# A change to a kernel

A Trainium2 kernel in raw Bass. Each change is traced through the code before it is run; then its result is given, and at the end why.

## The inputs

From the reference program:

~~~python
D_MODEL = 2048
BATCH = 1
SEQ = 256
DEPTH = 2
N_A = DEPTH // 2
N_B = DEPTH - N_A
EXPAND = 2
D_INNER = EXPAND * D_MODEL
SSM_HEAD_DIM = 64
N_SSM_HEADS = D_INNER // SSM_HEAD_DIM
D_STATE = 128
N_GROUPS = 8
HEADS_PER_GROUP = N_SSM_HEADS // N_GROUPS
CONV_W = 4
CONV_DIM = D_INNER + 2 * N_GROUPS * D_STATE
IN_DIM = D_INNER + CONV_DIM + N_SSM_HEADS
CHUNK = 128
DIFF_HEAD_DIM = 64
N_DIFF_HEADS = D_MODEL // (2 * DIFF_HEAD_DIM)
Q_BLOCK = 128
NUM_BUCKETS = 32
MAX_DISTANCE = 128
D_FF = 4 * D_MODEL
NORM_EPS = 1e-6
kernel_name = "yoco_mamba2_diffattn_block"
~~~

The reference program's inputs, by name, type and shape:

~~~text
x: float32 [1, 256, 2048]
a_in_proj: float32 [1, 2048, 10304]
a_conv_w: float32 [1, 4, 6144]
a_conv_b: float32 [1, 6144]
a_dt_bias: float32 [1, 64]
a_A_log: float32 [1, 64]
a_D: float32 [1, 64]
a_gate_norm_w: float32 [1, 4096]
a_out_proj: float32 [1, 4096, 2048]
kv_norm_w: float32 [2048]
w_k: float32 [2048, 2048]
w_v: float32 [2048, 2048]
rel_bias: float32 [32, 16]
b_w_q: float32 [1, 2048, 2048]
b_lambda_q1: float32 [1, 64]
b_lambda_k1: float32 [1, 64]
b_lambda_q2: float32 [1, 64]
b_lambda_k2: float32 [1, 64]
b_subln_w: float32 [1, 128]
b_out_proj: float32 [1, 2048, 2048]
norm_pre_mix: float32 [2, 2048]
norm_post_mix: float32 [2, 2048]
norm_pre_mlp: float32 [2, 2048]
norm_post_mlp: float32 [2, 2048]
mlp_w1: float32 [2, 2048, 8192]
mlp_w2: float32 [2, 8192, 2048]
~~~

## The kernel

This version passes the check below. Parts that the changes do not touch are left out, as marked.

~~~python
from contextlib import ExitStack
import numpy as np
import concourse.bass as bass
from concourse import mybir
F32 = mybir.dt.float32
F32R = mybir.dt.float32r
I32 = mybir.dt.int32
BF16 = mybir.dt.bfloat16
ALU = mybir.AluOpType
ACT = mybir.ActivationFunctionType
AX = mybir.AxisListType.X
P = 128
D = 2048
S = 256
MT = S // P
DI = 2 * D
G = 8
R = 8
PD = 64
NS = 128
NH = G * R
TAPS = 4
XBC0 = DI
B0 = XBC0 + DI
C0 = B0 + G * NS
DT0 = C0 + G * NS
HEADS = 16
HG = 4
QG = HEADS // HG
DH = 64
FF = 4 * D
BLK = 512
KT = D // P
NT = D // BLK
PIECES = 4
BUCKETS = 32
MAX_DISTANCE = 128
LAMBDA_INIT = 0.8 - 0.6 * float(np.exp(-0.3))
MASKED = -1.0e30
LEAD = 4
SLAB = 1024
SMALL_LOADS = 9
RING = 4
UNIT = 512
# ... lines 45 to 50 stand in the diff
SPREAD_BANK = (None, 6, 2, 6)
AWAKE_BANK = 2
END_TURNED = ((1, 1024, 1536), (2, 1536, 1792))
END_PARTS = ((0, 0, 0, 512), (0, 1, 0, 512), (0, 2, 0, 512), (0, 3, 0, 512),
             (1, 0, 0, 512), (1, 1, 0, 512), (1, 2, 0, 512), (1, 3, 0, 256), (1, 3, 256, 512))
END_PART_BANKS = (0, 1, 2, 3, 4, 5, 6, 7, 0)
END_AWAKE = 14
X_PIECES = ((0, 256), (256, 512), (512, 1024), (1024, 1536), (1536, 2048))
X_PIECE = (0, 1, 2, 2, 3, 3, 4, 4)
H_PIECES = ((0, 128), (128, 256), (256, 512), (512, 1024), (1024, 1536), (1536, 2048))
H_PIECE = ((0, 1), (2, 2), (3, 3), (3, 3), (4, 4), (4, 4), (5, 5), (5, 5))
LAST_PARTS = ((0, 0, 512), (1, 0, 256), (1, 256, 512))
AWAKE, FIRST_AWAKE = 24, (10, 13, 4)
H_STEPS = MT * len(H_PIECES)
Y_SUMS = MT * NT + 1
SEED_BITS, SEED_SLOPE, SEED_PLUS = 0x5F1FFFF9, 0.703952253, 2.38924456
CUBIC = 0.375 ** 0.5
def bucket_bounds():
    exact = BUCKETS // 2
    n = np.arange(S)
    large = exact + (np.log(np.maximum(n, 1).astype(np.float32) / exact)
                     / np.float32(np.log(MAX_DISTANCE / exact)) * (BUCKETS - exact)).astype(np.int32)
# ... lines 73 to 85 stand in the diff
        self.n = number
        self.raw, self.split = n % RING, n % LEAD
        self.used = number + 1
        self.arrived = 16 * (n // RING + 1)
class Phase:
    def __init__(self, slabs, blocks, before, per_block=1):
        self.slabs, self.blocks, self.per_block, self.next = slabs, blocks, per_block, None
        self.first = self.block0 = self.ready0 = 0
        if before:
            before.next = self
            self.first = before.first + before.slabs
            self.block0 = before.block0 + before.blocks
            self.ready0 = before.ready0 + before.blocks * before.per_block
    def slab(self, k, t=0, per=0):
        if per == 0 and k >= self.slabs:
            return self.next.slab(k - self.slabs) if self.next else None
        assert per % LEAD == 0 and per % RING == 0
        n = self.first + k
        slab = Slab(n, n + t * per)
        slab.arrived += t * (16 * per // RING)
        return slab
    def features(self, b):
        return self.ready0 + self.per_block * (b + 1)
def shift_ahead(order, k):
    return SHIFT.get(order[k + LEAD][0], 0) if k + LEAD < len(order) else 0
def above(value, floor=0):
    return not isinstance(value, int) or value > floor
def is_last(g, blocks=QG):
    return isinstance(g, int) and g == blocks - 1
class Tally:
    def __init__(self, engine, sem):
        self.engine, self.sem, self.base, self.k, self.at = engine, sem, 0, 0, 0
    def mark(self, ins):
        ins.then_inc(self.sem, 1)
        self.k += 1
    def wait(self, back=0):
        self.engine.wait_ge(self.sem, self.at + self.k - back)
    def enter(self, t, per):
        self.base, self.k = self.base + self.k, 0
        self.at = self.base + t * per
    def leave(self, trips, per):
        assert self.k == per, f"{self.k} marks in the loop body, not {per}"
        self.base, self.k = self.base + per * trips, 0
        self.at = self.base
def column_bcast(ap, n):
    return ap.unsqueeze(2).to_broadcast([ap.shape[0], ap.shape[1], n])
def piece(n):
    return slice(n * D // PIECES, (n + 1) * D // PIECES)
def build(nc, w, out):
    mix = Phase(1 + 20 + 7 * 28 + 8, G, None)
    mlp0 = Phase(8 + 7 * 32 + 24, FF // BLK, mix)
    att = Phase(4 * 24 + 4 * 8, QG, mlp0, per_block=HG)
    mlp1 = Phase(8 + 7 * 32 + 24, FF // BLK, att)
    END_K = 248
    FIRST_HELD = mlp1.first + 244
    END_SPLITS = {0: (244, 245), 1: (246,), 2: (247,), 3: (248,), 4: (249, 250), 5: (251,), 6: (252, 253), 7: (254, 255)}
    in_proj, out_proj = w["a_in_proj"][0], w["a_out_proj"][0]
    w_q, w_k, w_v, o_proj = w["b_w_q"][0], w["w_k"], w["w_v"], w["b_out_proj"][0]
    def units(*names):
        return [(n, i) for n, c in names for i in range(c)]
    MIX_FIRST = units(("xs", 5)) + units(("dt", 1)) + units(("xs", 8))[5:] + units(("bc", 4), ("z", 8))
    FIRST_TURNS = {0: (0, 1), 3: (4, 5), 4: (6, 7)}
    MIX_BODY = units(("xs", 8), ("bc", 4), ("acc", 8), ("z", 8))
    MIX_LAST = units(("xs", 8), ("bc", 4), ("z", 8), ("acc", 8))
    ACC = units(("acc", 8))
    MLP_FIRST = [(u, i) for i in range(3) for u in ("up", "next")] + units(("up", 8))[3:] + units(("next", 8))[3:]
    MLP_BODY = units(("acc0", 8), ("up0", 8), ("acc1", 8), ("up1", 8))
    MLP_LAST = units(("acc0", 8), ("acc1", 8))
    UP_BLOCK = {"up": 0, "next": 1, "up0": 2, "up1": 3}
    RS_SPREAD, RS_USED = ("next", 3), ("next", 4)
    MLP_X_TURNS = {("up", 0): 1, ("next", 0): 2, ("next", 1): 3, ("up", 2): 4, ("next", 2): 5, ("up", 3): 6, ("up", 4): 7}
# ... lines 157 to 163 left out
    ADDED_BLOCKS = (0, 0, 1, 1)
# ... lines 165 to 169 left out
    BANKS_OF = {mix: MIX_OUT_BANKS, mlp0: MLP_OUT_BANKS, att: OUT_BANKS, mlp1: MLP_OUT_BANKS}
    LAST_BANKS = {mix: (5, 6, 7), mlp0: (6, 7, 0), att: (5, 6, 7), mlp1: (6, 7, 0)}
# ... lines 172 to 174 left out
    with ctx:
# ... lines 176 to 208 left out
        part = sb("part", [P, MT, NT + 2 + PIECES])
        ssy, ssh = part[:, :, 0:NT + 1], part[:, :, NT + 2:]
        ssy_and_eps, ssh_and_eps = part[:, :, 0:NT + 2], part[:, :, NT + 1:]
# ... lines 212 to 216 left out
        rs_q = sb("rs_q", [P, MT])
        ps = ctx.enter_context(nc.psum_tensor("ps", [P, 8, BLK], F32))
# ... lines 219 to 262 left out
        qt = mb("qt", [P, HG, S])
        kt_ = mb("kt", [P, HG, S])
        v = mb("v", [P, MT, BLK])
        tab = mb("tab", [P, HG, S])
# ... lines 267 to 269 left out
        ob = mb("ob", [P, HG, MT, P])
        ssa = mb("ssa", [P, HG, MT])
# ... lines 272 to 278 left out
        hi_ready, lo_ready, slab_used = sem("hi_ready"), sem("lo_ready"), sem("slab_used")
# ... lines 280 to 286 left out
        y_zeroed, acc_added, part_done, part_added = sem("y_zeroed"), sem("acc_added"), sem("part_done"), sem("part_added")
# ... lines 288 to 309 left out
        lg_done, lg_ready, ex_ready, at_ready, at_t, at_copied = (
            sem("lg_done"), sem("lg_ready"), sem("ex_ready"), sem("at_ready"), sem("at_t"), sem("at_copied"))
# ... lines 312 to 319 left out
        def _(sp):
# ... lines 321 to 389 left out
            for g in range(QG):
                for k, (unit, i) in enumerate(ATT[g]):
                    att_load(att.slab(ATT_STARTS[g] + k), unit, i, g)
            for k, (unit, i) in enumerate(ACC):
                out_load(att.slab(ATT_STARTS[QG] + k), i, QG - 1)
# ... lines 395 to 401 left out
        def _(pool):
# ... lines 403 to 429 left out
            def zero_y(r):
                pool.wait_ge(x_lo, KT // 2 * (r + 1))
                for nt in range(NT):
                    last = g_.memset(y[:, :, nt * BLK:(nt + 1) * BLK], 0.0)
                last.then_inc(y_zeroed, 1)
            def next_postw(r, vec):
                pool.wait_ge(yw_ready, NT * r)
# ... lines 437 to 492 left out
            def tab_load(g):
                src = bass.AP(tensor=bias_dram.tensor, offset=g * (HG * (P + S)) + 1,
                              ap=[[1, P], [P + S, HG], [1, S]])
# ... lines 496 to 500 left out
            with pool.Fori(0, QG - 1) as t:
                pool.wait_ge(lg_ready, HG * (t + 1))
# ... lines 503 to 511 left out
        def _(act):
# ... lines 513 to 552 left out
            def output_norm(ph, r, i):
                added = NT * (ph.block0 + ph.blocks - 1)
                if i == 1:
                    root_table()
                for nt in {2: (0,), 4: (1,), 6: (2,)}.get(i, ()):
                    act.wait_ge(acc_added, added + nt + 1)
# ... lines 559 to 562 left out
                for n, (t, lo, hi) in enumerate(LAST_PARTS):
                    if n < 2:
                        act.wait_ge(part_added, 2 * r + n + 1)
                    else:
                        act.wait_ge(acc_added, added + NT)
                    sc.activation(junk[:, MT + t, lo:hi], y[:, t, (NT - 1) * BLK + lo:(NT - 1) * BLK + hi], ACT.Square,
                                  accum_out=ssy[:, t, NT - 1 + n // 2:NT + n // 2]).then_inc(y_sq, 1)
# ... lines 570 to 574 left out
            def root_table():
                sc.activation(spare[:, :], part[:, 0, NT + 1:NT + 2], ACT.Sqrt)
# ... lines 577 to 693 left out
            def mlp(ph, r, col):
# ... lines 695 to 724 left out
                if ph is mlp0:
# ... lines 726 to 730 left out
                for n, (t, nt, lo, hi) in enumerate(END_PARTS):
# ... lines 732 to 738 left out
                    if n in (NT - 1, len(END_PARTS) - 1):
# ... lines 740 to 742 left out
            def attend(j, p, plan=USUAL_PLAN):
                for i in range(HG):
                    n = HG * p + i
                    if j == plan.logits[i] + 1:
                        act.wait_ge(lg_ready, n + 1)
# ... lines 748 to 753 left out
                    if j == plan.turn_weights[i]:
                        act.wait_ge(at_t, n + 1)
                        sc.activation(att_t[:, :], ps[:, plan.weights_bank, 0:S + P], ACT.Copy).then_inc(at_copied, 1)
                    if j == plan.out[i]:
                        act.wait_ge(o_done, n + 1)
                        for c in range(MT):
                            square_sum(c, ps[:, plan.out_bank, c * P:(c + 1) * P], ssa[:, i, c:c + 1], o_sq)
                    if j == plan.turn_out[i]:
                        act.wait_ge(ot_done, n + 1)
                        sc.activation(att_b[p][0][:, i, :], ps[:, plan.turned_banks[i], 0:S], ACT.Copy, scale=subw[:, :]).then_inc(b_hi, 1)
            def att_step(first, g, unit, i):
# ... lines 765 to 772 left out
                if (unit, i) == ("k", 7 if first else 0):
                    sc.activation(qt[:, :, :].rearrange("p f s -> p (f s)"), ps[:, 0:2, :].rearrange("p b n -> p (b n)"),
# ... lines 775 to 783 left out
                if unit in OUT_BLOCK and is_last(g):
                    attend(i + 8 * (unit == "out2"), g, LAST_PLAN)
# ... lines 786 to 788 left out
            for g in range(QG):
                steps(att, ATT_STARTS[g], ATT[g], lambda u, i: att_step(g == 0, g, u, i))
            steps(att, ATT_STARTS[QG], ACC, lambda u, i: output_norm(att, 2, i), urgent=True)
# ... lines 792 to 798 left out
        def _(dve):
# ... lines 800 to 872 left out
            def add_output(ph, b, i, banks=OUT_BANKS):
# ... lines 874 to 878 left out
                if ph is mix:
# ... lines 880 to 882 left out
                    last.then_inc(acc_added, 1)
                    return
                ve.tensor_tensor(out=cols, in0=cols, in1=ps[:, bank:bank + 2, :], op=ALU.add).then_inc(acc_added, 1)
# ... lines 886 to 904 left out
            def weigh_y(r, nt, halves=range(MT)):
                dve.wait_ge(postw_in, 16 * (r + 1))
                dve.wait_ge(y_sq, Y_SUMS * (r + 1) if nt == NT - 1 else Y_SUMS * r + MT * (nt + 1))
# ... lines 908 to 913 left out
            def last_output(ph, r, i):
# ... lines 915 to 917 left out
                for n, (t, lo, hi) in enumerate(LAST_PARTS):
# ... lines 919 to 922 left out
                    cols, total = y[:, t, (NT - 1) * BLK + lo:(NT - 1) * BLK + hi], ps[:, LAST_BANKS[ph][n], lo:hi]
                    if ph is mix:
# ... lines 925 to 928 left out
                    ins.then_inc(part_added if n < 2 else acc_added, 1)
# ... lines 930 to 932 left out
            def residual(r, n):
                lo, hi = H_PIECES[n]
                dve.wait_ge(yw_ready, NT * r + lo // BLK + 1)
# ... lines 936 to 942 left out
            def boundary(r, ph, col):
# ... lines 944 to 951 left out
                if ph is att:
# ... lines 953 to 974 left out
            def end_factor(t):
                dve.wait_ge(y_sq, Y_SUMS * 3 + (Y_SUMS if t else NT))
# ... lines 977 to 983 left out
            def last_norm():
                dve.wait_ge(postw_in, 16 * 4)
                dve.wait_ge(acc_added, NT * (mlp1.block0 + mlp1.blocks - 1))
# ... lines 987 to 1022 left out
            chain.mark(ve.memset(ssy[:, 0, NT:], 0.0))
            ve.memset(part[:, :, NT + 1:NT + 2], 1e-6 * D).then_inc(rows_cleared, 1)
# ... lines 1025 to 1176 left out
            def mlp(ph, r, col):
                def unit_sums(which, b):
                    if above(b, 1):
                        dve.wait_ge(u_low, 14 * (r // 2) + b - 1)
                        link(ve.tensor_tensor(out=relu[:, :, :].rearrange("p n (f s) -> p (n f) s", f=2), in0=ps[:, 0:4, 0:S],
                                              in1=relu[:, :, :].rearrange("p n (f s) -> p (n f) s", f=2), op=ALU.add))
                    for n in range(2):
                        sums = relu[:, n, :] if above(b, 1) else ps[:, UP_BANKS[which][n], :]
                        ve.scalar_tensor_tensor(out=relu[:, n, :].rearrange("p (f s) -> p f s", f=2),
                                                in0=sums.rearrange("p (f s) -> p f s", f=2), scalar=0.0,
                                                in1=rs_row[:, :].unsqueeze(1).to_broadcast([P, 2, S]),
                                                op0=ALU.max, op1=ALU.mult).then_inc(u_ready, 1)
                def unit_lo(which, b):
                    dve.wait_ge(u_ready, 2 * (8 * (r - 1) + b + 1))
                    for n in range(2):
                        chain.mark(ve.tensor_tensor(out=sq[:, n, :], in0=relu[:, n, :], in1=relu[:, n, :], op=ALU.mult))
                    dve.wait_ge(b_hi, ph.features(b))
                    for n in range(2):
                        chain.wait(back=1 - n)
                        last = ve.tensor_tensor(
                            out=blo[which][:, 2 * n:2 * n + 2, :].rearrange("p f s -> p (f s)"), in0=sq[:, n, :],
                            in1=bhi[which][:, 2 * n:2 * n + 2, :].rearrange("p f s -> p (f s)").bitcast(F32), op=ALU.subtract)
                    last.then_inc(h_ready, 1)
                def first_step(unit, i):
                    if (unit, i) == ("up", 0):
                        residual(r - 1, 4)
                    if (unit, i) == ("up", 1):
                        weigh_y(r - 1, 3)
                    if (unit, i) == ("up", 4):
                        inverse_rms_of_h(r)
                    if (unit, i) != ("up", 0) and (unit, i) in MLP_X_TURNS:
                        x_halves(r, (MLP_X_TURNS[unit, i],), col)
                    if (unit, i) == ("next", 1):
                        residual(r - 1, 5)
                    if (unit, i) == ("up", 4):
                        diagonal(rsh, rms_ready)
                    if (unit, i) == RS_USED:
                        if r == 1:
                            dve.wait_ge(bias_out, 16)
                        dve.wait_ge(rs_row_ready, r)
                        unit_sums(0, 0)
                        unit_lo(0, 0)
                    if (unit, i) == ("next", 7):
                        unit_sums(1, 1)
                def sums_first(unit, i, b):
                    if i == 7 and unit in UP_BLOCK:
                        unit_sums(UP_BLOCK[unit] % 2, b + UP_BLOCK[unit])
                def step(unit, i, b):
                    if unit[:3] == "acc":
                        add_output(ph, b + int(unit[3:]), i, MLP_OUT_BANKS)
                    if i == 2 and unit in ("acc0", "acc1"):
                        unit_lo(int(unit == "acc0"), b + (1 if unit == "acc0" else 2))
                steps(ph, 0, MLP_FIRST, first_step)
                dve.wait_ge(y_zeroed, r + 1)
                with dve.Fori(0, 7) as t:
                    chain.enter(t, 6)
                    steps(ph, 16, MLP_BODY, lambda u, i: step(u, i, 2 * t), t, 32, early=lambda u, i: sums_first(u, i, 2 * t))
                chain.leave(7, 6)
                if ph is mlp1:
                    for k in END_SPLITS:
                        for n in END_SPLITS[k]:
                            split(ph.slab(n))
                        dve.wait_ge(slab_used, ph.slab(240 + k).used)
                        step("acc0", k, 14)
                    return
                steps(ph, 240, MLP_LAST, lambda u, i: last_output(ph, r, i) if u == "acc1" else step(u, i, 14), urgent=True,
                      early=lambda u, i: weigh_first(r, i) if u == "acc1" else None, late=lambda: weigh_y(r, 1))
            mlp(mlp0, 1, 32)
            boundary(1, att, 16)
            def attend(j, p, plan=USUAL_PLAN):
                for i in range(HG):
                    n = HG * p + i
                    if j == plan.logits[i]:
# ... lines 1250 to 1258 stand in the diff
                        ve.tensor_reduce(nmax[i % 2][:, 0:2], l[:, :, 0:S], AX, ALU.max, negate=True)
                        chain.wait()
                        ve.tensor_reduce(nmax[i % 2][:, 2:4], l[:, :, S:], AX, ALU.max, negate=True).then_inc(lg_ready, 1)
                    if j == plan.weigh[i]:
                        dve.wait_ge(ex_ready, n + 1)
                        if i >= 2:
                            dve.wait_ge(at_t, n - 1)
                        l, a = lg[i % 2], at[i % 2]
                        link(ve.reciprocal(rinv[:, :], psum_[i % 2][:, :]))
                        link(ve.tensor_tensor(out=rinv[:, 1:4:2], in0=rinv[:, 1:4:2],
                                              in1=neglam[:, 0:1].to_broadcast([P, 2]), op=ALU.mult))
                        for q, cols in enumerate((slice(0, S), slice(S, S + P))):
                            chain.mark(ve.tensor_scalar(l[:, 1, cols], l[:, 1, cols], rinv[:, 2 * q + 1:2 * q + 2], None,
                                                        ALU.mult))
                        for q, cols in enumerate((slice(0, S), slice(S, S + P))):
                            chain.wait(back=1 - q)
                            last = ve.scalar_tensor_tensor(out=a[:, cols], in0=l[:, 0, cols], scalar=rinv[:, 2 * q:2 * q + 1],
                                                           in1=l[:, 1, cols], op0=ALU.mult, op1=ALU.add)
                        last.then_inc(at_ready, 1)
                    if j == plan.out[i]:
                        dve.wait_ge(o_sq, 2 * n + 2)
                        inverse_rms(rsa, ssa[:, i, :], P, 1e-5)
                        for c in range(MT):
                            ve.tensor_scalar(ob[:, i, c, :], ps[:, plan.out_bank, c * P:(c + 1) * P], rsa[:, c:c + 1], None,
                                             ALU.mult).then_inc(o_ready, 1)
                    if j == plan.turn_out[i]:
                        dve.wait_ge(b_hi, att.ready0 + n + 1)
                        ve.scalar_tensor_tensor(out=att_b[p][1][:, i, :], in0=ps[:, plan.turned_banks[i], 0:S], scalar=subw[:, :],
                                                in1=att_b[p][0][:, i, :].bitcast(F32), op0=ALU.mult, op1=ALU.subtract)\
                            .then_inc(h_ready, 1)
            def att_step(first, g, unit, i):
                if first and unit == "k" and (unit, i) in ATT_X_TURNS:
                    x_halves(2, (ATT_X_TURNS[unit, i],), 16)
                if first and unit == "q" and i > 0 and (unit, i) in ATT_XK:
                    xk_halves((ATT_XK[unit, i],))
                if first and (unit, i) == ("q", 1):
                    weigh_y(1, 2, (1,))
                    residual(1, 4)
                if first and (unit, i) == ("k", 1):
                    weigh_y(1, 3)
                if first and (unit, i) == ("q", 2):
                    residual(1, 5)
                if first and (unit, i) == ("q", 4):
                    inverse_rms_of_h(2)
                    diagonal(rsh, rms_ready)
                    link(ve.tensor_scalar(rs_q[:, :], rsh, DH ** -0.5, None, ALU.mult))
                if unit in "qk" and not first:
                    attend(i + 8 * (unit == "k"), g - 1)
                if (unit, i) == ("k", 7):
                    if first:
                        dve.wait_ge(rs_row_ready, 2)
                    ve.tensor_tensor(out=kt_[:, :, :], in0=ps[:, 3:5, :].rearrange("p b (f s) -> p (b f) s", f=2),
                                     in1=rs_row[:, :].unsqueeze(1).to_broadcast([P, HG, S]), op=ALU.mult).then_inc(k_copied, 1)
                if unit == "v":
                    attend(i - 8, g)
                if unit in OUT_BLOCK:
                    if (unit, i) == ("out0", 0):
                        dve.wait_ge(y_zeroed, 3)
                    if is_last(g):
                        attend(i + 8 * (unit == "out2"), g, LAST_PLAN)
                    add_output(att, OUT_BLOCK[unit], i)
            dve.wait_ge(subw_ready, 1)
            for g in range(QG):
                steps(att, ATT_STARTS[g], ATT[g], lambda u, i: att_step(g == 0, g, u, i))
            steps(att, ATT_STARTS[QG], ACC, lambda u, i: last_output(att, 2, i), urgent=True,
                  early=lambda u, i: weigh_first(2, i), late=lambda: weigh_y(2, 1))
            boundary(2, mlp1, 48)
            mlp(mlp1, 3, 48)
            last_norm()
        @block.tensor
        def _(pe):
            te = nc.tensor
            def three(outs, lhs, rhs, start, stop):
                (lh, ll), (rh, rl) = lhs, rhs
                te.matmul(outs, lh, rh, start=start, stop=False, skip_group_check=True)
                te.matmul(outs, lh, rl, start=False, stop=False, skip_group_check=True)
                return te.matmul(outs, ll, rh, start=False, stop=stop, skip_group_check=True)
# ... lines 1336 to 1348 left out
            def feature_major_wide(s, i):
                pe.wait_ge(lo_ready, s.n + 1)
                wh, wl = slot(s, 2)
                for f in range(4):
                    for j in range(2):
                        k = 2 * i + j
                        c = slice(f * P, (f + 1) * P)
                        te.matmul(ps[:, f, :].rearrange("p (q n) -> p q n", q=2), wh[:, j, c], xboth[:, :, k, :], start=k == 0,
                                  stop=False, skip_group_check=True)
                        last = te.matmul(ps[:, f, 0:S], wl[:, j, c], xhi[:, k, :], start=False, stop=k == KT - 1,
# ... lines 1359 to 1392 left out
            def turn_dt():
                pe.wait_ge(dt_rows, 1)
                for c in range(MT):
                    last = te.transpose(ps[:, 7, c * NH:(c + 1) * NH], cumt[:, c * P:(c + 1) * P], ident[0:NH, 0:NH])
                last.then_inc(dt_done, 1)
            def output(ph, s, i, b, block, banks=OUT_BANKS, ends=False):
# ... lines 1399 to 1401 left out
                a = 4 * (ph.block0 + b) + nt
                if i % 2 == 0 and ph is not mix and (nt >= 2 or ph in (mlp0, mlp1) or is_last(b, ph.blocks) or (ph is att and b == 2)):
                    pe.wait_ge(acc_added, a - 1)
                if ends and nt == NT - 1:
# ... lines 1406 to 1408 left out
            def transpose_scaled_x(i):
# ... lines 1410 to 1412 left out
                for j in range(2):
                    for t in range(MT):
                        k = 2 * i + j
                        last = te.transpose(ps[:, TURN_BANKS[0][i][j], j * S + t * P:j * S + (t + 1) * P], y[:, t, k * P:(k + 1) * P],
                                            ident[:, :])
                last.then_inc(xt_done, 1)
            def high_first(s, i, turns=()):
# ... lines 1420 to 1425 left out
                for f, j in tiles:
                    te.matmul(outs[f], wh[:, j, cols[f]], xhi[:, 2 * i + j, :], start=i + j == 0 and f % 2 == 0, stop=False,
# ... lines 1428 to 1431 left out
                for f, j in tiles:
                    te.matmul(outs[f], wl[:, j, cols[f]], xhi[:, 2 * i + j, :], start=False, stop=False, skip_group_check=True)
                pe.wait_ge(x_lo, i + 1)
                for f, j in tiles:
                    last = te.matmul(outs[f], wh[:, j, cols[f]], xlo[:, 2 * i + j, :], start=False, stop=False, skip_group_check=True)
                last.then_inc(slab_used, 1)
            def transpose_x(r, i):
# ... lines 1439 to 1442 left out
                for j in range(2):
                    k = 2 * i + j
                    for t in range(MT):
                        pe.wait_ge(h_new, H_STEPS * (r - 1) + MT * H_PIECE[i][j] + (t + 1 if i == 0 else MT))
                        last = te.transpose(ps[:, TURN_BANKS[r][i][j], j * S + t * P:j * S + (t + 1) * P], h[:, t, k * P:(k + 1) * P],
# ... lines 1448 to 1451 left out
            def first_slab(r, s):
# ... lines 1453 to 1458 left out
                for f in range(4):
                    te.matmul(outs[f], wh[:, 0, cols[f]], xhi[:, 0, :], start=f % 2 == 0, stop=False, skip_group_check=True)
                    te.matmul(outs[f], wl[:, 0, cols[f]], xhi[:, 0, :], start=False, stop=False, skip_group_check=True)
                pe.wait_ge(x_first_lo, r)
                for f in range(4):
                    te.matmul(outs[f], wh[:, 0, cols[f]], xlo[:, 0, :], start=False, stop=False, skip_group_check=True)
# ... lines 1465 to 1468 left out
            def keep_awake(times=AWAKE, bank=AWAKE_BANK):
                for n in range(times):
                    te.transpose(ps[:, bank, (n % 4) * P:(n % 4 + 1) * P], ident[:, :], ident[:, :])
            def spread_rs(r):
                pe.wait_ge(rms_ready, MT * r)
                for t in range(MT):
                    last = te.matmul(ps[:, SPREAD_BANK[r], t * P:(t + 1) * P], ones[:, :], diag[:, t, :], start=True, stop=True,
# ... lines 1476 to 1480 left out
            te.transpose(ps[:, 2, 0:32], par_rows[0:32, 0, :], ident[0:32, 0:32]).then_inc(par_t, 1)
# ... lines 1482 to 1484 left out
            def turn_rows():
                pe.wait_ge(small_in, 16 * SMALL_LOADS)
                for i in range(4):
                    last = te.transpose(ps[:, 2, i * P:(i + 1) * P], par_rows[:, i, :], ident[:, :])
                last.then_inc(par_t, 1)
            def spread(g):
                pe.wait_ge(silu_done, 2 * g + 2)
                for c in range(MT):
                    for f in range(4):
                        last = te.transpose(ps[:, c, f * P:(f + 1) * P], conv[:, f, c * P:(c + 1) * P], ident[:, :])
                last.then_inc(spread_done, 1)
                te.transpose(ps[:, 2, 0:P], conv[:, 4, 0:P], ident[:, :])
                for c in range(MT):
                    cs = slice(c * P, (c + 1) * P)
                    last = te.matmul(ps[:, 2, (c + 1) * P:(c + 2) * P], conv[:, 4, cs], conv[:, 5, cs],
                                     start=True, stop=True, skip_group_check=True)
                last.then_inc(spread_done, 1)
            def mix_step(first, g, unit, i, s):
# ... lines 1503 to 1513 left out
                if unit == "z":
                    if i == 0 and not first:
                        pe.wait_ge(acc_added, 4 * added - (0 if last_group else 1))
                    feature_major(s, i, (3, 4), x)
                if unit == "acc":
                    if last_group:
# ... lines 1520 to 1523 left out
                        if i == 6:
                            pe.wait_ge(acc_added, 4 * (G - 2) + 1)
                    else:
                        if i == 4:
                            pe.wait_ge(pre_ready, 3 * g + 2)
                        if i == 6:
                            pe.wait_ge(acc_added, 4 * (g - 1) + 2)
# ... lines 1531 to 1540 left out
                if first and (unit, i) == ("bc", 1):
                    pe.wait_ge(cum_ready, 1)
                    for c in range(MT):
                        last = te.transpose(ps[0:NH, 7, c * P:(c + 1) * P], cum[:, c, :], ident[:, :])
                    last.then_inc(cumt_done, 1)
                if (unit, i) == SPREAD[z_first]:
                    if not z_first:
                        pe.wait_ge(acc_added, 4 * (g - 1) + 3)
                    spread(g)
                if (unit, i) == STATE[z_first]:
# ... lines 1551 to 1554 left out
                    te.matmul(ps[:, 7, :], bt[:, :], xe[:, :], start=True, stop=True).then_inc(state_done, 1)
                if (unit, i) == ("z", 7):
                    if not first:
                        pe.wait_ge(acc_added, 4 * added)
                    pe.wait_ge(pool_ready, g + 1)
                    for c in range(MT):
                        pe.wait_ge(mt_ready, 2 * g + c + 1)
                        for r in range(R):
                            col = (r // 2 % 2) * S + c * P
                            te.matmul(ps[r % 2 * PD:(r % 2 + 1) * PD, 5 + r // 4, col:col + P], xd[:, c, r * PD:(r + 1) * PD],
                                      m[:, c, r, :], start=True, stop=True, skip_group_check=True)
                    pe.wait_ge(state_ready, g + 1)
                    for f in range(4):
                        last = te.matmul(ps[:, 2, f * P:(f + 1) * P], state[:, f * P:(f + 1) * P], conv[:, 5, P:],
                                         start=True, stop=True, skip_group_check=True)
                    last.then_inc(y_done, 1)
            def decays():
                pe.wait_ge(da_ready, 1)
                for c in range(MT):
                    te.matmul(ps[:, 7, c * NH:(c + 1) * NH], causal[:, :], da[:, c, :], start=True, stop=True,
                              skip_group_check=True)
                te.matmul(ps[:, 7, 2 * NH:3 * NH], ones[:, :], da[:, 0, :], start=True, stop=True,
                          skip_group_check=True).then_inc(cum_done, 1)
            def sum_squares(g):
                pe.wait_ge(g_added, g)
                for c in range(MT):
                    last = te.matmul(ps[:, 7, c:c + 1], zs[:, 0, c * P:(c + 1) * P], ones[:, 0:1], start=True, stop=True,
                                     skip_group_check=True)
                last.then_inc(g_summed, 1)
            for k, (unit, i) in enumerate(MIX_FIRST):
                for n in FIRST_TURNS.get(k, ()):
                    transpose_scaled_x(n)
                if k == 0:
                    keep_awake(FIRST_AWAKE[2], 0)
                if k < 4:
                    high_first(mix.slab(k), i, (2, 3) if k == 1 else ())
                    continue
                if unit == "dt":
                    pe.wait_ge(x_lo, KT // 2)
                    head_major(mix.slab(k))
                    continue
                if unit == "xs":
                    pe.wait_ge(x_lo, i + 1)
                mix_step(True, 0, unit, i, mix.slab(k))
            with pe.Fori(0, G - 2) as t:
                for k, (unit, i) in enumerate(MIX_BODY):
                    mix_step(False, t + 1, unit, i, mix.slab(21 + k, t, 28))
            for k, (unit, i) in enumerate(MIX_LAST):
                mix_step(False, G - 1, unit, i, mix.slab(189 + k))
            for k, (unit, i) in enumerate(ACC):
                if i % 2 == 0:
                    pe.wait_ge(acc_added, 4 * (G - 1) + (2 if i == 6 else i // 2 - 2))
                output(mix, mix.slab(217 + k), i, G - 1, last_b, MIX_OUT_BANKS, ends=True)
            keep_awake()
            def mlp(ph, r):
                def up(s, i, b, which):
                    if not above(b, 1):
                        feature_major(s, i, UP_BANKS[which], x)
                        return
                    if i == 0:
                        pe.wait_ge(u_ready, 2 * (8 * (r - 1) + b))
                    feature_major_wide(s, i)
                def step(unit, i, b, s, ends=False):
                    if unit in UP_BLOCK:
                        up(s, i, b + UP_BLOCK[unit], UP_BLOCK[unit] % 2)
                    else:
                        output(ph, s, i, b + int(unit[3:]), (bhi[int(unit[3:])], blo[int(unit[3:])]), MLP_OUT_BANKS, ends)
                for k, (unit, i) in enumerate(MLP_FIRST):
                    if k == 0:
                        first_slab(r, ph.slab(0))
                    else:
                        if unit == "up":
                            pe.wait_ge(x_lo, KT // 2 * r + i + 1)
                        step(unit, i, 0, ph.slab(k))
                    if (unit, i) in MLP_X_TURNS:
                        transpose_x(r, MLP_X_TURNS[unit, i])
                    if (unit, i) == RS_SPREAD:
                        spread_rs(r)
                with pe.Fori(0, 7) as t:
                    for k, (unit, i) in enumerate(MLP_BODY):
                        step(unit, i, 2 * t, ph.slab(16 + k, t, 32))
                for k, (unit, i) in enumerate(MLP_LAST if ph is mlp0 else MLP_LAST[:8]):
                    step(unit, i, 14, ph.slab(240 + k), ends=unit == "acc1")
            mlp(mlp0, 1)
            keep_awake()
# ... lines 1640 to 1653 stand in the diff
                        pe.wait_ge(at_copied, n + 1)
                        if i > 0:
                            pe.wait_ge(o_ready, MT * n)
                        te.matmul(ps[:, plan.out_bank, P:2 * P], att_t[:, 0:P], v[:, 0, i * P:(i + 1) * P], start=True, stop=False,
                                  skip_group_check=True)
                        te.matmul(ps[:, plan.out_bank, P:2 * P], att_t[:, P:2 * P], v[:, 1, i * P:(i + 1) * P], start=False, stop=True,
                                  skip_group_check=True)
                        te.matmul(ps[:, plan.out_bank, 0:P], att_t[:, 2 * P:], v[:, 0, i * P:(i + 1) * P], start=True, stop=True,
                                  skip_group_check=True).then_inc(o_done, 1)
                    if j == plan.turn_out[i]:
                        pe.wait_ge(o_ready, MT * (n + 1))
                        pe.wait_ge(lg_ready, HG * (p + 1))
                        if i >= 2 and plan is USUAL_PLAN:
                            pe.wait_ge(h_ready, att.ready0 + n - 1)
                        for c in range(MT):
                            last = te.transpose(ps[:, plan.turned_banks[i], c * P:(c + 1) * P], ob[:, i, c, :], ident[:, :])
                        last.then_inc(ot_done, 1)
                    if j == plan.turn_weights[i]:
                        pe.wait_ge(at_ready, n + 1)
                        if i > 0:
                            pe.wait_ge(at_copied, n)
                        for b in range(3):
                            last = te.transpose(ps[:, plan.weights_bank, b * P:(b + 1) * P], at[i % 2][:, b * P:(b + 1) * P], ident[:, :])
                        last.then_inc(at_t, 1)
            def att_step(first, g, unit, i, s):
# ... lines 1679 to 1684 stand in the diff
                        pe.wait_ge(o_ready, MT * HG * g)
                    token_major(s, i, 8, 5, xk, lo=SHIFT[unit])
                    if i == 1:
                        pe.wait_ge(q_copied, g + 1)
                        pe.wait_ge(k_copied, g + 1)
                        if not first:
# ... lines 1691 to 1696 stand in the diff
                    if is_last(g):
                        attend(i + 8 * (unit == "out2"), g, LAST_PLAN)
# ... lines 1699 to 1704 stand in the diff
            for k, (unit, i) in enumerate(ATT[0]):
                if k == 0:
                    first_slab(2, att.slab(0))
                else:
                    if unit == "q":
                        pe.wait_ge(x_lo, KT + i + 1)
                    if unit == "k":
                        pe.wait_ge(xk_lo, i + 1)
                    att_step(True, 0, unit, i, att.slab(k))
                if (unit, i) in ATT_X_TURNS:
                    transpose_x(2, ATT_X_TURNS[unit, i])
                if (unit, i) == ("k", 6):
                    spread_rs(2)
            for g in range(1, QG):
                for k, (unit, i) in enumerate(ATT[g]):
                    att_step(False, g, unit, i, att.slab(ATT_STARTS[g] + k))
            for k, (unit, i) in enumerate(ACC):
                output(att, att.slab(ATT_STARTS[QG] + k), i, QG - 1, att_b[QG - 1], ends=True)
            keep_awake()
            mlp(mlp1, 3)
            def end_output(n):
                t, nt, lo, hi = END_PARTS[n]
                if n == NT:
                    pe.wait_ge(acc_added, NT * (mlp1.block0 + mlp1.blocks - 1))
                if n == len(END_PARTS) - 1:
                    pe.wait_ge(end_added, 1)
                for i in range(2):
                    s = mlp1.slab(END_K + 2 * nt + i)
                    pe.wait_ge(lo_ready, s.n + 1)
                    wh, wl = slot(s, 2)
                    for j in range(2):
                        k, c = 2 * i + j, slice(t * P, (t + 1) * P)
                        last = three(ps[:, END_PART_BANKS[n], lo:hi], (bhi[1][:, k, c], blo[1][:, k, c]),
                                     (wh[:, j, lo:hi], wl[:, j, lo:hi]), start=k == 0, stop=k == 3)
                last.then_inc(end_part, 1)
            pe.wait_ge(h_ready, mlp1.features(mlp1.blocks - 1))
            for n in range(len(END_PARTS)):
                end_output(n)
            pe.wait_ge(end_added, NT)
            for bank, lo, hi in END_TURNED:
                te.matmul(ps[:, bank, 0:hi - lo], ident[:, :], h[:, 1, lo:hi], start=True, stop=False, skip_group_check=True)
            keep_awake(END_AWAKE, END_PART_BANKS[3])
            pe.wait_ge(end_diag, 1)
            for n, (bank, lo, hi) in enumerate(END_TURNED):
                pe.wait_ge(end_weighed, 5 + n)
                te.matmul(ps[:, bank, 0:hi - lo], diag[:, 1, :], y[:, 1, lo:hi], start=False, stop=True,
                          skip_group_check=True).then_inc(end_done, 1)
INPUTS = ["x", "a_in_proj", "a_conv_w", "a_conv_b", "a_dt_bias", "a_A_log", "a_D", "a_gate_norm_w", "a_out_proj",
          "kv_norm_w", "w_k", "w_v", "rel_bias", "b_w_q", "b_lambda_q1", "b_lambda_k1", "b_lambda_q2", "b_lambda_k2",
          "b_subln_w", "b_out_proj", "norm_pre_mix", "norm_post_mix", "norm_pre_mlp", "norm_post_mlp",
          "mlp_w1", "mlp_w2"]
def kernel(**inputs):
    import concourse.bacc as bacc
    from concourse.bass_utils import run_bass_kernel_spmd
    nc = bacc.Bacc("TRN2", target_bir_lowering=False, num_devices=1)
    arrays, aps = {}, {}
    for name in INPUTS:
        arrays[name] = np.ascontiguousarray(inputs[name])
        aps[name] = nc.dram_tensor(name, arrays[name].shape, mybir.dt.from_np(arrays[name].dtype),
                                   kind="ExternalInput").ap()
    out = nc.dram_tensor("out", (1, S, D), F32, kind="ExternalOutput").ap()
    build(nc, aps, out)
    return run_bass_kernel_spmd(nc, [arrays], core_ids=[0]).results[0]["out"]
~~~

## The check

Each version is built for the chip and then run in the instruction-level simulator with its race detector on. The run must end, and the outputs must be finite and agree with the reference within bounds. A version can fail by a data race, a semaphore race, a deadlock, NaN or inf, wrong values, a read of memory that it has not written, or a refusal by the build. The simulator fills memory that was never written with NaN and refuses most reads of bytes that still belong to an earlier tile.

## Change 1, to the kernel above

~~~diff
--- before.py
+++ after.py
@@ -45,6 +45,7 @@
 X_PHASE, KV_PHASE, B_PHASE = 32, 32, (0, 0)
 SLOT = SLAB + UNIT // 4
 SHIFT = {"v": KV_PHASE // 4}
+LOGIT_BANKS = ((2, 7), (3, 4))
 MLP_TURNS = ((4, 7), (5, 5), (6, 6), (7, 7), (4, 4), (5, 5), (6, 6), (7, 7))
 TURN_BANKS = (((3, 3), (4, 4), (5, 5), (6, 6), (2, 2), (7, 7), (3, 3), (4, 4)), MLP_TURNS,
               ((5, 7), (6, 6), (2, 2), (7, 7), (5, 5), (6, 6), (2, 2), (7, 7)), MLP_TURNS)
@@ -73,13 +74,13 @@
     bucket = np.where(n < exact, n, np.minimum(large, BUCKETS - 1))
     return [int(np.argmax(bucket >= b)) for b in range(BUCKETS)] + [S]
 class Plan:
-    def __init__(self, logits, weigh, turn_weights, out, turn_out, weights_bank, out_bank, turned_banks):
-        self.logits, self.weigh, self.turn_weights = logits, weigh, turn_weights
+    def __init__(self, made, pairs, logits, weigh, turn_weights, out, turn_out, weights_bank, out_bank, turned_banks):
+        self.made, self.pairs, self.logits, self.weigh, self.turn_weights = made, pairs, logits, weigh, turn_weights
         self.out, self.turn_out = out, turn_out
         self.weights_bank, self.out_bank, self.turned_banks = weights_bank, out_bank, turned_banks
-USUAL_PLAN = Plan((-7, -4, 0, 2), (-5, -2, 4, 6), (3, 5, 7, 9), (5, 7, 9, 11), (7, 9, 11, 13),
+USUAL_PLAN = Plan((-7, -7, 0, 0), (0, 1, 0, 1), (-7, -4, 0, 2), (-5, -2, 4, 6), (3, 5, 7, 9), (5, 7, 9, 11), (7, 9, 11, 13),
                   5, 6, (7, 2, 7, 2))
-LAST_PLAN = Plan((-7, -4, 0, 2), (-5, -2, 4, 6), (3, 5, 7, 9), (5, 7, 9, 11), (7, 9, 11, 13),
+LAST_PLAN = Plan((-7, -7, 0, 2), (0, 1, 0, 0), (-7, -4, 0, 2), (-5, -2, 4, 6), (3, 5, 7, 9), (5, 7, 9, 11), (7, 9, 11, 13),
                  0, 1, (7, 2, 7, 2))
 class Slab:
     def __init__(self, n, number):
@@ -1250,9 +1251,10 @@
                         dve.wait_ge(lg_done, n + 1)
                         dve.wait_ge(tab_in, 16 * (p + 1))
                         l = lg[i % 2]
+                        pair = LOGIT_BANKS[plan.pairs[i]]
                         for t, cols, bias in ((1, slice(0, S), tab[:, i, ::-1]), (0, slice(S, S + P), tab[:, i, P - 1::-1])):
                             for c in range(2):
-                                last = ve.scalar_tensor_tensor(out=l[:, c, cols], in0=ps[:, 2 + 5 * c, cols], scalar=rs_q[:, t:t + 1],
+                                last = ve.scalar_tensor_tensor(out=l[:, c, cols], in0=ps[:, pair[c], cols], scalar=rs_q[:, t:t + 1],
                                                                in1=bias, op0=ALU.mult, op1=ALU.add)
                             chain.mark(last)
                         chain.wait(back=1)
@@ -1640,14 +1642,17 @@
             def attend(j, p, plan=USUAL_PLAN):
                 for i in range(HG):
                     n = HG * p + i
-                    if j == plan.logits[i]:
-                        if i > 0:
+                    if j == plan.made[i]:
+                        pair = LOGIT_BANKS[plan.pairs[i]]
+                        if i == 2:
+                            pe.wait_ge(lg_ready, n)
+                        if i == 3 and plan is LAST_PLAN:
                             pe.wait_ge(lg_ready, n)
                         for c in range(2):
                             cs = slice(c * DH, (c + 1) * DH)
-                            te.matmul(ps[:, 2 + 5 * c, 0:S], qt[cs, i, P:], kt_[cs, i, :], start=True, stop=True,
+                            te.matmul(ps[:, pair[c], 0:S], qt[cs, i, P:], kt_[cs, i, :], start=True, stop=True,
                                       skip_group_check=True)
-                            last = te.matmul(ps[:, 2 + 5 * c, S:S + P], qt[cs, i, 0:P], kt_[cs, i, 0:P], start=True,
+                            last = te.matmul(ps[:, pair[c], S:S + P], qt[cs, i, 0:P], kt_[cs, i, 0:P], start=True,
                                              stop=True, skip_group_check=True)
                         last.then_inc(lg_done, 1)
                     if j == plan.out[i]:
@@ -1679,6 +1684,8 @@
                 if unit == "q":
                     feature_major(s, i, (0, 1), x)
                 if unit == "k":
+                    if i == 0 and not first:
+                        pe.wait_ge(lg_ready, HG * g)
                     feature_major(s, i, (3, 4), xk)
                 if unit == "v":
                     if i == 0 and not first:
@@ -1691,6 +1698,8 @@
                             pe.wait_ge(h_ready, att.features(g - 1))
                     attend(i - 8, g)
                 if unit in OUT_BLOCK:
+                    if i == 0:
+                        pe.wait_ge(lg_ready, HG * g + 2)
                     if i == 2:
                         pe.wait_ge(v_copied, g + 1)
                     output(att, s, i, OUT_BLOCK[unit], att_b[OUT_BLOCK[unit]])
@@ -1699,6 +1708,8 @@
                 if unit in "qk" and not first:
                     if (unit, i) == ("q", 0):
                         pe.wait_ge(v_copied, g)
+                        if ADDED_BLOCKS[g] > 0:
+                            pe.wait_ge(acc_added, NT * (att.block0 + ADDED_BLOCKS[g]) - 1)
                     if (unit, i) == ("q", 3):
                         pe.wait_ge(acc_added, NT * (att.block0 + ADDED_BLOCKS[g]))
                     attend(i + 8 * (unit == "k"), g - 1)
~~~

### Trace

1. Hunks in order.
 - `LOGIT_BANKS = ((2, 7), (3, 4))` is new.
 - `Plan` gains `made` (the step at which PE makes logits) and `pairs` (which bank pair). USUAL: made (-7,-7,0,0), pairs (0,1,0,1). LAST: made (-7,-7,0,2), pairs (0,1,0,0).
 - DVE's logit read goes from bank `2 + 5 * c` to `pair[c]`.
 - PE's logit matmuls are made at `plan.made[i]`, into `pair[c]`. The wait on `lg_ready` remains for i == 2, and for i == 3 under LAST_PLAN only.
 - PE "k" step 0, not first: new wait `lg_ready >= HG * g`.
 - PE out units, step 0: new wait `lg_ready >= HG * g + 2`.
 - PE "q" step 0, `ADDED_BLOCKS[g] > 0`: new wait `acc_added >= NT * (block0 + added) - 1`.

2. Do PE and DVE agree on the pair? "v" steps call `attend(i - 8, g)` with USUAL_PLAN on both engines. The last group's out units use LAST_PLAN on both. Heads 0 and 1 are made in "v", where both plans hold pairs 0 and 1. For p = 3, heads 2 and 3 are seen only through LAST_PLAN, pair 0 on both sides. For p = 0..2 they use pairs 0 and 1 on both sides. `lg_done` rises once per head in PE order, and DVE waits `lg_done, n + 1`. The writer and reader match.

3. Layout of the groups. ATT itself is left out. After group 0 the printed lines place q, k, v in order, with v followed by any out unit (`pe.wait_ge(v_copied, g + 1)` at i == 2 would otherwise be unmet). `ADDED_BLOCKS = (0, 0, 1, 1)` puts out0 in group 1, and `i + 8 * (unit == "out2")` puts the other two in group 3. OUT_BANKS is not printed either. The "v" wait at i == 2 and the two-bank add suggest (3,4) for nt 0 and 2, and v's banks (5,6) for nt 1 and 3.

4. Group 0, "v" step 1. PE now writes head 0 into 2,7 and head 1 into 3,4 without a wait between. Could banks 3,4 still hold k? The k product is read by DVE `in0=ps[:, 3:5, :]` with `.then_inc(k_copied, 1)`, and PE runs `pe.wait_ge(k_copied, g + 1)` at i == 1 before `attend(i - 8, g)`. That read is finished. Bank 2 held spread_rs(2), consumed before rs_row_ready 2, which DVE awaits before the k copy, so the same wait covers it.

5. The second pair while DVE reads the first: DVE starts head 0 at lg_done 1 on banks 2,7 while PE writes 3,4. These are different banks, and the Trainium skill's collision rule counts bank by quadrant. No conflict there.

6. Row tiles: c = 0 contracts partitions 0..63 and c = 1 partitions 64..127. The Trainium skill says different row tiles may not write one bank at the same time. Bank 3 gets only c = 0 and bank 4 only c = 1, as 2 and 7 do. The two matmuls in one bank come from one row tile, write disjoint columns 0:256 and 256:384, and each is a whole group with start and stop, so the clearing of written-bits harms nothing.

7. Group 1, "q" step 0, p = 0. `made` 0 fires for heads 2 and 3. Head 2 waits `lg_ready >= 2`: DVE has finished heads 0 and 1, so both pairs are read out (the increment rides on the last reduce, after the chained PSUM reads). Head 3 has no wait of its own but follows head 2 in PE order and uses 3,4, last read for head 1. The value 2 covers it. ADDED_BLOCKS[1] is 0, and no out unit has run.

8. "k" step 0 of group 1 writes 3,4 again. Head 3's logits of p = 0 are there until DVE's j = 2. The new `lg_ready >= 4` counts all four heads, and it stands before `feature_major(s, i, (3, 4), xk)`. Can it hang? DVE reaches j = 2 at "q" step 2, whose inputs are head 3's lg_done (posted at q 0), tab_in, and slabs PE has already used. Nothing in the printed part of that step waits on "k".

9. Group 1, "v" 1 again: banks 2,7 served as turned banks for p = 0. The printed `h_ready, att.features(g - 1)` precedes attend, and DVE's h_ready follows its wait on b_hi, so ACT's read is done too. Banks 3,4 are released by k_copied 2.

10. out0 in group 1 writes 3,4 at steps 0 and 1. Head 1's logits of p = 1 (n = 5) were made at v 1 and are read at DVE's v 4. The new wait is `4 * 1 + 2 = 6`, just past n = 5. DVE's v 4 needs lg_done 6, tab_in and slabs used earlier. The wait closes the reuse and does not hang.

11. Group 2, "q" 0, p = 1: heads 2 and 3 made. Bank pair 3,4 last held out0's nt = 2. With B the out0 block index, the adds bring acc_added to 4B+1, 4B+2, 4B+3, 4B+4. The new wait is 4(B + 1) - 1 = 4B + 3, so nt = 2 has been read; nt = 3 is in the other pair. Is there a question of DVE not getting there? It adds nt = 2 around out0 step 5, before the q steps of group 2. Head 2's wait is lg_ready 6, already met. Group 3 has the same acc_added target, passed long before.

12. Group 3, LAST_PLAN: out step 0 waits lg_ready 14, then head 2 (n = 14) waits 14 and goes to 2,7. Head 3 (n = 15) is made at j = 2 and waits 15 before overwriting 2,7. DVE reads head 2 at j = 0 and head 3 at j = 2. The second out unit's wait of 14 is already met. Outputs use no logit bank still live, since heads 2 and 3 avoid 3,4.

13. Turned outputs into 7 and 2 still wait `lg_ready, HG * (p + 1)`, met after DVE's j = 2; the first is at j = 7. `lg[i % 2]`, tab and ACT timing follow `logits`, whose values are unchanged. qt and kt are now read earlier by PE, while their rewrites stay at "k" 0 and "k" 7, so that distance only grows.

14. Semaphores: lg_ready, lg_done and acc_added here each rise from one queue in order, so no wait can be met by a stray increment. Operands are the old ones with another bank index, legal as before.

15. Forecast: the riskiest new access is head 3's logits in banks 3,4 at "q" 0 of group 2, right after out0. `pe.wait_ge(acc_added, NT * (att.block0 + ADDED_BLOCKS[g]) - 1)` closes it, with `pe.wait_ge(lg_ready, HG * g)` before k reuses the pair. The unprinted OUT_BANKS is the remaining doubt. No fault found; a pass is expected.

Verdict before the run: it passes the check (chance of passing: 90 in 100).

### Result

The version passed the check. It also gave the right result on a Trainium2 chip.

## Why change 1 passed

A near version failed with a data race:

~~~text
PsumBankConflict: PSUM bank conflict (core 0): PE WRITE(ps) and the earlier DVE READ(ps) both use PSUM bank 3, partitions 0-31, and nothing orders them: the earlier instruction is DVE instruction #1644 and engine PE is only synchronized with DVE instructions through #1642.
Prior Instruction I-5585 : DVE TensorTensor wait:S[lo_ready]>=539 out=[dt.float32@y_set+1024:[[4096, 128], [2048, 2], [1, 512]]] in=[dt.float32@y_set+1024:[[4096, 128], [2048, 2], [1, 512]], dt.float32@ps_set+1536:[[4096, 128], [1, 1024]]] op=AluOpType.add  update:S[acc_added]++1
[cut]
~~~

From that version to this one:

~~~diff
--- before.py
+++ after.py
@@ -1709,4 +1709,6 @@
                     if (unit, i) == ("q", 0):
                         pe.wait_ge(v_copied, g)
+                        if ADDED_BLOCKS[g] > 0:
+                            pe.wait_ge(acc_added, NT * (att.block0 + ADDED_BLOCKS[g]) - 1)
                     if (unit, i) == ("q", 3):
                         pe.wait_ge(acc_added, NT * (att.block0 + ADDED_BLOCKS[g]))
~~~

The change could most easily have broken at "q" step 0 of group 2. `USUAL_PLAN` makes head 3 there (`made` 0, `pairs` 1), so PE starts logits in banks 3 and 4.

The near version's message names the earlier access: a DVE add reading `ps_set+1536`, 1024 wide, which is banks 3 and 4, into `y_set+1024`, which is nt = 2. It increments `acc_added`. The PE write to bank 3 is not identified; likely it is head 3's logit matmul.

The near version lacked only the two lines at "q" 0. `att.block0` is 8 + 16 = 24, so after out0 its four adds bring `acc_added` to 97, 98, 99, 100. When PE made out0's nt = 3 it had waited only for a - 1 = 98, the nt = 1 add. The older wait for 100 stands at "q" 3, after the write at "q" 0. The new wait is 4 * 25 - 1 = 99, exactly the nt = 2 add.

In the kernel before the change all logits went to banks 2 and 7, so the nt = 2 add never met them. The deciding rule, ordering two engines that use one PSUM bank, comes from the message and from the Trainium skill's PSUM page.

The trace in hindsight. Step 11 decided it: 4B + 3 with B = 24 is 99, the add the near run shows unordered. Steps 3, 10, 11 and 12 rested on the unprinted `OUT_BANKS` and `ATT`; the message settles banks 3 and 4 for nt = 2. The banks of nt = 0, 1 and 3 stay unprinted, and "around out0 step 5" in step 11 is a guess from left-out lines.

Step 13 overstates: "that distance only grows". For heads 0 and 2 `made` equals `logits`, and under `LAST_PLAN` so does head 3, so their distance is unchanged; only head 1, and head 3 under `USUAL_PLAN`, move earlier. The conclusion survives.

To carry over. When a kernel's PSUM products move to another bank pair, find the last reader of that pair on each group trip and check that a wait that covers that very reader stands before the first write, not some steps later.
